# A change to a kernel

A Trainium2 kernel in raw Bass. Each change is traced through the code before it is run; then its result is given, and at the end why.

## The inputs

From the reference program:

~~~python
D_MODEL = 1024
BATCH = 1
SEQ = 256
DEPTH = 1
RWKV_HEADS = 8
RWKV_HD = 64
RWKV_W = RWKV_HEADS * RWKV_HD
DECAY_LORA = 64
ICLR_LORA = 64
VRES_LORA = 32
GATE_LORA = 128
LNX_EPS = 64e-5
SB_HEADS = 8
SB_HD = 64
SB_W = SB_HEADS * SB_HD
SB_BLOCK = 128
MEM_LEN = 256
MEM_HEADS = 4
MEM_HD = 128
MEM_W = MEM_HEADS * MEM_HD
N_BRANCH = 3
BRANCH_W = 512
D_FF = 2816
CONV_W = 3
NORM_EPS = 1e-6
RWKV_SPLITS = (RWKV_W, RWKV_W, RWKV_W, DECAY_LORA, ICLR_LORA, GATE_LORA)
RWKV_COLS = sum(RWKV_SPLITS)
IN_COLS = RWKV_COLS + 3 * SB_W + MEM_W + N_BRANCH * D_MODEL
DEPTH_2 = 2
N_A = DEPTH_2 // 2
N_B = DEPTH_2 - N_A
M_HEADS = 4
M_DQK = 128
M_DV = D_MODEL // M_HEADS
M_CHUNK = 64
M_SPLITS = [M_HEADS * M_DQK, 2 * M_HEADS * M_DQK, 2 * M_HEADS * M_DQK + M_HEADS * M_DV,
            2 * M_HEADS * M_DQK + 2 * M_HEADS * M_DV, 2 * M_HEADS * M_DQK + 2 * M_HEADS * M_DV + M_HEADS]
M_IN = 2 * M_HEADS * M_DQK + 2 * M_HEADS * M_DV + 2 * M_HEADS
A_HEADS = 8
MOBA_TOPK = 3
def setup_inputs(seed=0):
    out = dict(first_inputs(seed))
    for name, value in second_inputs(seed + 1).items():
        if name != "x":
            out[name + "_2"] = value
    return out
def setup_inputs(seed=0):
    import zlib
    import numpy as np
    out = dict(_drawn_inputs(seed))
    spreads = {}
    factors = {'decay_w2': 6.812,
     'iclr_a0': 4.123,
     'k_k': 4.18,
     'k_a': 2.86,
     'lnx_g': 3.355,
     'lnx_b': 8.0,
     'sb_q_norm_g': 6.12,
     'sb_k_norm_g': 5.764,
     'mem_norm_g': 8.0,
     'mem_q_norm_g': 8.0,
     'mem_k_norm_g': 8.0,
     'conv_b': 3.658,
     'a_h_norm_2': 5.182,
     'kv_norm_2': 8.0,
     'k_norm_2': 8.0,
     'b_norm_2': 8.0,
     'b_q_norm_2': 8.0,
     'f_conv_b_2': 6.134}
    for name, (base, spread) in spreads.items():
        noise = np.random.default_rng([zlib.crc32(name.encode()), seed]).standard_normal(out[name].shape)
        drawn = base * np.exp(spread * noise) if base else spread * noise
        out[name] = __import__('jax').numpy.asarray(drawn.astype(out[name].dtype))
    for name, factor in factors.items():
        out[name] = (out[name] * factor).astype(out[name].dtype)
    return out
~~~

## The kernel

This version passes the check below. Parts that the changes do not touch are left out, as marked.

~~~python
from contextlib import ExitStack
import concourse.bass as bass
from concourse import mybir
import numpy as np
F32 = mybir.dt.float32
F32R = mybir.dt.float32r
ALU = mybir.AluOpType
ACT = mybir.ActivationFunctionType
AX = mybir.AxisListType
P = 128
T = 256
TT = T // P
D = 1024
KD = D // P
# ... lines 15 to 19 left out
SLOT = 8
RING = 8
HRING = 4
# ... lines 23 to 30 left out
PCOL, _at = {}, 0
for _n, _k in PARAMS:
    PCOL[_n] = _at
    _at += _k
NPAR = _at
NPAR1 = PCOL["cw0"]
# ... lines 37 to 104 left out
def slot_ends():
    ends, blocks = {}, 0
    for i, n in enumerate(LIN):
# ... lines 108 to 111 left out
        ends[n] = -(-blocks // SLOT)
        if token and n[-1] == "1":
            ends[LIN[i - 1]] = ends[n]
    return ends
# ... lines 116 to 122 stand in the diff
       "mo2", "mo3", "tr0.v", "tr0.b"]
SM += [f"qd{i}" for i in range(16)] + [f"mm{t}" for t in range(TT)]
SM += [f"l0x{g}" for g in range(2)] + [f"l0t{g}" for g in range(2)]
for _l in range(1, 6):
    SM += [f"l{_l}p{g}" for g in range(2)]
    SM += [n for g in range(2) for n in (([f"l{_l}x{g}"] if _l < 5 else []) + [f"l{_l}t{g}"])]
SM += [n for t in range(TT) for n in (f"ut{t}", f"zz{t}")]
for _q in range(4):
    SM += ([f"sa{_q}"] if _q else []) + ([f"st{_q}"] if _q < 3 else [])
SM += ["y0", "y1"] + ["mean0", "mean1", "var0", "var1"]
SM += ["r2", "r3", "gt", "gcol"]
SM += ["mb0", "sc0", "mb1", "sc1", "dn0", "nm0", "mb2", "sc2", "dn1", "nm1", "hn0", "mb3", "sc3",
# ... lines 135 to 139 left out
def program(nc, ins, out):
    ctx = ExitStack()
    with ctx:
        sems = {}
        def sem(name):
            if name not in sems:
                sems[name] = ctx.enter_context(nc.semaphore(name))
            return sems[name]
# ... lines 148 to 152 left out
        def bank(name):
            r, i = unit[name]
            return (psA if r == "A" else psB)[i % 4]
# ... lines 156 to 161 left out
        def freed(name):
            return free(name), unit[name][1] // 4 + 1
# ... lines 164 to 167 left out
        arena2 = ctx.enter_context(nc.sbuf_tensor("arena2", [P, int((ARENA - MID) * KB)], F32))
# ... lines 169 to 179 left out
        ring = [view(4 * i, 1, SLOT * P) for i in range(RING)]
        upper = [view(32 + 4 * i, 1, SLOT * P) for i in range(HRING)]
        con1 = view(48, 1, NCON1)
        par = view(57.75, 1, NPAR)
        assert NCON1 <= 9.75 * KB and NPAR <= 2.75 * KB
        small = view(60.5, 1, 128)
        rstd = view(61, 1, T)
        wgate = view(62, KD, 8)
        HH = view(62.5, KD, T)
        HL = view(70.5, KD, T)
# ... lines 190 to 195 left out
        SG = view(r0, 4, T)
        LC = view(r0 + 4, 4, T)
        AA = view(r0 + 8, 4, T)
# ... lines 199 to 202 left out
        KM = view(r0 + 28, 4, T)
# ... lines 204 to 217 left out
        memH = view(z0 + 8, KD, T)
        tok = view(z0, 8, 512)
        sbqk = view(z1, 8, T)
# ... lines 221 to 239 left out
        xT = view(z1 + 32, KD, T)
# ... lines 241 to 290 left out
        def pcol(name, i=0, rows=P):
            return par[0:rows, PCOL[name] + i:PCOL[name] + i + 1]
        ident, ones, bones = cst("ident"), cst("ones"), cst("bones")
# ... lines 294 to 300 stand in the diff
            row = int(MID * KB) if first else int((ARENA - MID) * KB)
            part_, at = ap.offset // row, ap.offset % row + (0 if first else int(MID * KB))
            for (a, b), place in zip(places, rounded):
                if a * KB <= at < b * KB:
                    w = int((b - a) * KB)
                    return bass.AP(tensor=place, offset=part_ * w + at - int(a * KB),
                                   ap=[[w, ap.ap[0][1]]] + [list(x) for x in ap.ap[1:]])
            raise AssertionError(at / KB)
        def both(x, k):
            a, b = fr(x[0][:, k, :]), fr(x[1][:, k, :])
# ... lines 311 to 313 left out
        def memT(k):
            return mem_half[k // 4][:, k % 4:k % 4 + 1, :]
        def rd(ap):
            return fr(ap).bitcast(F32)
        def bc(ap, n):
            return ap.unsqueeze(1).to_broadcast([ap.shape[0], n, ap.shape[1]])
        def ready(eng, name, n=1):
            eng.wait_ge(sem(name), n)
        def up_loop(eng, body, first, last=None):
            for j in range(4):
                first(j)
# ... lines 325 to 332 left out
        def _(sp):
            nslots = ins["w"].shape[0]
            assert nslots % RING == 0
# ... lines 336 to 345 stand in the diff
                at = []
                for q in (2 * (s - B0), 2 * (s - B0) + 1):
                    m, n = BR[q // 3]
                    h = 3 * (3 * m + ORDER.index(n)) + q % 3
                    at.append((B0 + h // 2) * P * SLOT * P + h % 2 * 512)
                assert at[1] > at[0]
                sp.dma_start(ring[s % RING].rearrange("p (a n) -> p a n", a=2),
                             bass.AP(tensor=ins["w"].tensor, offset=at[0],
                                     ap=[[SLOT * P, P], [at[1] - at[0], 2], [1, 512]]))\
                    .then_inc(sem(f"w{s % RING}"), 16)
            i1 = -(-B1 // RING)
            for s in range(RING, i1 * RING):
                sp.wait_ge(sem("slots_used"), s - RING + 1)
# ... lines 359 to 362 left out
            with sp.Fori(i1, nslots // RING) as i:
                for j in range(RING):
                    sp.wait_ge(sem("slots_used"), i * RING + (j - RING + 1))
                    slot(i, j)
            ready(sp, "x_final", KD)
            sp.dma_start(out, xT).then_inc(sem("stored"), 16)
            sp.wait_ge(sem("stored"), 16)
        @block.tensor
        def _(pe):
            state = {"slot": 0, "blk": 0, "A": 0, "B": 0, "inc": False}
            def mm(o, l, r, start, stop, shared=False):
                ins_ = nc.tensor.matmul(o, l, r, start=start, stop=stop, skip_group_check=shared)
                if state["inc"]:
# ... lines 376 to 385 stand in the diff
                    state["slot"], state["blk"] = s + 1, 0
                c = slice(b * P, (b + n) * P)
                return fr(upper[s % HRING][:, c]), fr(ring[s % RING][:, c])
            def mm3(o, w, x, start, stop, turn=False, shared=False):
                for n, (a, b) in enumerate(((0, 0), (1, 0), (0, 1))):
                    l, m = (x[b], w[a]) if turn else (w[a], x[b])
                    last = mm(o, l, m, start and n == 0, stop and n == 2, shared)
                return last
            def part(x, *at):
                return fr(x[0][at]), fr(x[1][at])
            def open_(name):
                r, i = unit[name]
                assert state[r] == i, (name, i, state[r])
                state[r] += 1
                if i >= 4:
                    pe.wait_ge(free(name), i // 4)
                return bank(name)
            def close(ins_, name):
                ins_.then_inc(full(name)[0], 1)
            def project(names, src, wait=None, nk=KD):
                for n, name in enumerate(names):
# ... lines 407 to 413 stand in the diff
                    close(last, name)
            def mm_sum(o, w, x, k, start, stop):
                mm(o[:, :], w[0], both(x, k), start, False)
                return mm(o[:, 0:T], w[1], fr(x[0][:, k, :]), False, stop)
            def project_sum(names, src, nk=KD, ready_k=None):
                for n, name in enumerate(names):
                    o = open_(name)
                    for k in range(nk):
                        w = weights(1)
# ... lines 423 to 426 left out
            def project_first(name, src, wait, per=1):
# ... lines 428 to 430 left out
                for m in range(2):
# ... lines 432 to 434 left out
                    for k in range(6):
                        if m == 0:
                            ready(pe, wait, k // per + 1)
                        mm3(o[:, m * T:(m + 1) * T], w[m][k], part(src, slice(0, P), k), k == 0 and m == 0, False,
                            shared=True)
                for m in range(2):
                    for k in range(6, KD):
                        if m == 0:
                            ready(pe, wait, k // per + 1)
# ... lines 444 to 448 left out
            def project_tok(names, src, wait=None, ks=range(KD)):
                o = [bank(n) if ks[0] else open_(n) for n in names]
                for k in ks:
                    w = weights(4)
                    if wait:
                        pe.wait_ge(sem(wait), k + 1)
# ... lines 455 to 465 left out
            def reduce_pairs(names, lhs, src, s, n0=0):
                for u, name in enumerate(names):
# ... lines 468 to 470 left out
            H = (HH, HL)
            project(["rw0"], (xgH, xgL), "xg")
            project(["rw1"], (xgH, xgL))
            pe.wait_ge(sem("ld_con"), 16)
            sum_squares("rx", "x", sqx)
            project([f"rw{u}" for u in range(2, 7)], (xgH, xgL))
            sum_squares("rm", "m", sq1)
# ... lines 478 to 484 stand in the diff
                    cs = slice((2 * u + m) * P, (2 * u + m + 1) * P)
                    last = [mm(o[n][:, m * T:(m + 1) * T], lora[64 * n:64 * n + 64, cs],
# ... lines 487 to 493 stand in the diff
                    c = 2 * u + m
# ... lines 495 to 511 stand in the diff
                    w = weights(4)
                    for t in range(TT):
                        ts = slice(t * P, (t + 1) * P)
                        last = mm3(o[t][:, :], w, (fr(memH[:, k, ts]), fr(memT(k)[:, 0, ts])),
# ... lines 516 to 518 left out
            def sb_scores(c):
                o = [open_(f"z{2 * c}"), open_(f"z{2 * c + 1}")]
                if c == 0:
                    ready(pe, "sb_n", 4)
                for n, b in enumerate((0, 64)):
                    mm(o[n][:, 0:T], sbqk[b:b + 64, 4 + c, 0:P], sbqk[b:b + 64, c, :], True, True)
                for n, b in enumerate((0, 64)):
                    close(mm(o[n][:, T:T + P], sbqk[b:b + 64, 4 + c, P:T], sbqk[b:b + 64, c, P:T], True, True),
                          f"z{2 * c + n}")
# ... lines 528 to 532 left out
            def sb_values(c):
# ... lines 534 to 536 left out
                    mm(o[64 * hh:64 * hh + 64, 0:T], sbv[:, 0, c * P + 64 * hh:c * P + 64 * hh + 64],
                       zb[:, 2 * c + hh, 0:T], True, False)
                for hh in range(2):
# ... lines 540 to 556 stand in the diff
            open_("mv1")
            mem_tok(range(2))
            for u, name in enumerate(("mqn0", "mqn1", "mkn0", "mkn1")):
# ... lines 560 to 748 left out
            def ffn(f, rms):
                a0, s0 = unit[f"up{f}.0"][1], state["slot"]
                assert state["blk"] == 0 and state["A"] == a0
                def up(i, j):
                    ai = a0 + j
                    pe.wait_ge(sem(f"freeA{ai % 4}"), i + ai // 4)
                    for m in range(2):
                        s = s0 + 2 * j + m
                        pe.wait_ge(sem("w_rest"), i * 8 + (s + 1))
# ... lines 758 to 764 left out
                def first(j):
# ... lines 766 to 910 left out
        def _(act):
# ... lines 912 to 916 left out
            def split_one(s, use):
                act.wait_ge(sem(f"w{s % RING}"), use * 16)
                A(fr(upper[s % HRING]), ring[s % RING], ACT.Copy).then_inc(sem("w_upper"), 1)
            def split_to(end):
                while split[0] < min(end, nslots):
                    s = split[0]
                    if s >= HRING:
                        ready(act, "slots_used", s - HRING + 1)
                    split_one(s, s // RING + 1)
                    split[0] += 1
            split, nslots = [0], ins["w"].shape[0]
            def take(name):
                if name in SLOT_END:
                    split_to(SLOT_END[name] + 2)
                act.wait_ge(*full(name))
                return bank(name)
# ... lines 933 to 937 left out
            def release(ins_, name):
                ins_.then_inc(free(name), 1)
            def A(o, i, f, **kw):
                return nc.scalar.activation(o, i, f, **kw)
# ... lines 942 to 945 left out
            def gained(tag, g, units, x):
                per = KD // len(units)
                for u, name in enumerate(units):
                    split_to(SLOT_END[name] + 2)
                    ready(act, x, u + 1)
                    for k in range(per * u, per * u + per):
                        A(fr(GX[tag][0][:, k, :]), xT[:, k, :], ACT.Copy, scale=pcol(g, k))\
# ... lines 953 to 955 left out
            def inverse_root(names, dst, n, s, slots=0):
                for u, name in enumerate(names):
                    release(A(dst[:, 2 * u:2 * u + 2, :], take(name)[:, :], ACT.Ln, bias=eps6,
                              scale=1.0 / n), name)
                split_to(slots)
                for u, name in enumerate(names):
# ... lines 962 to 974 stand in the diff
                act.dma_start(mem_half[n], ins["mem"][:, 4 * n:4 * n + 4, :]).then_inc(sem(f"ld_mem{n}"), 16)
            split_to(7)
            act.wait_ge(sem("ld_con"), 16)
            release(A(rstd, take("rx")[:, 0:T], ACT.Sqrt, bias=eps6, scale=1.0 / D), "rx")
            act.dma_start(lora[0:64, 0:512], ins["decay_w2"]).then_inc(sem("ld_lora"), 16)
            act.dma_start(lora[64:128, 0:512], ins["iclr_a2"]).then_inc(sem("ld_lora"), 16)
            act.dma_start(lora[:, 512:1024], ins["gate_g2"]).then_inc(sem("ld_lora"), 16)
            ready(act, "omm")
            split_to(8)
            def shift_own(u):
                act.wait_ge(*freed(f"rw{u}"))
                for m in range(2):
                    c = 2 * u + m
                    A(pb[:, c, :], raw[:, u % 2, m * T:(m + 1) * T], ACT.Copy, scale=omm[:, c:c + 1])\
                        .then_inc(sem("shift1"), 1)
# ... lines 990 to 1000 stand in the diff
            def copy2(name, dst):
                release(A(dst, take(name)[:, :], ACT.Copy), name)
            ready(act, "shift2", 7)
            A(pb[0:64, 12, :], pb[0:64, 12, :], ACT.Tanh).then_inc(sem("lora_in"), 1)
# ... lines 1005 to 1013 stand in the diff
                        last = A(dst[:, c, :], o[:, m * T:(m + 1) * T], ACT.Sigmoid, bias=pcol(b, c))
# ... lines 1015 to 1032 stand in the diff
                A(fr(memH[:, k:k + 1, :]), memT(k), ACT.Copy).then_inc(sem("h_m_upper"), 1)
            copy2("sv0", sbv[:, 0, :])
            copy2("sv1", sbv[:, 1, :])
            inverse_root(("sqn0", "sqn1", "skn0", "skn1"), sqs, 64, "sb_inv", SLOT_END["sv1"] + 3)
            copy2("mq0", mqk[:, 0:2, :])
            copy2("mq1", mqk[:, 2:4, :])
# ... lines 1039 to 1050 left out
                A(zb[:, 4 * f:4 * f + 4, :], zb[:, 4 * f:4 * f + 4, :], ACT.Exp).then_inc(sem("sb_p"), 1)
            def sb_out(c):
                release(A(ys[:, 4 + c, :], take(f"so{c}")[:, 0:T], ACT.Copy), f"so{c}")
# ... lines 1054 to 1059 stand in the diff
            sb_exp(1)
            for u, name in enumerate(("mqn0", "mqn1", "mkn0", "mkn1")):
                release(A(sqm[u], take(name)[:, :].rearrange("p (c n) -> p c n", c=2), ACT.Ln, bias=eps6,
# ... lines 1063 to 1065 left out
            for u, name in enumerate(("mqn0", "mqn1", "mkn0", "mkn1")):
# ... lines 1067 to 1107 left out
            A(fr(YH[:, 4:12, :]), ys[:, 4:12, :], ACT.Copy).then_inc(sem("ys_upper"), 1)
# ... lines 1109 to 1114 left out
            for g in range(2):
                o = take(f"l5t{g}").rearrange("p (i n) -> p i n", i=8)
                A(XT[0:CH, 8 * g:8 * g + 8, 0:CH], o[0:CH], ACT.Copy).then_inc(sem("act_aux"), 1)
# ... lines 1118 to 1125 left out
            def merged_upper(m):
                ready(act, "merged", m + 1)
                A(fr(mgH[:, m, :]), mg[:, m, :], ACT.Copy).then_inc(sem("merged_upper"), 1)
            for u in range(3):
                gate_of(u)
            for u in range(2):
                copy2(f"y{u}", YT[:, 2 * u:2 * u + 2, :])
# ... lines 1133 to 1138 left out
            act.wait_ge(*freed("var1"))
            A(YQ, YQ, ACT.Exp, scale=-0.5).then_inc(sem("y_inv"), 1)
            gate_of(5)
            gate_of(6)
            ready(act, "ys")
            A(fr(YH[:, 0:4, :]), ys[:, 0:4, :], ACT.Copy).then_inc(sem("ys_upper"), 1)
            act.dma_start(xT, ins["x"]).then_inc(sem("ld_x2"), 16)
            for u in range(7, 3 * KD):
                gate_of(u)
                if u > 2 * KD:
                    merged_upper(u - 2 * KD - 1)
            merged_upper(KD - 1)
            def ffn(f, rms_, g, xready):
                gained(f"f{f}", g, [xready[0] + str(u) for u in range(4)], xready[1])
                if f == 0:
                    act.dma_start(con2, ins["con"][:, NCON1:NCON]).then_inc(sem("ld_con2"), 16)
                s0 = SLOT_END[f"up{f}.0"] - 2
                assert split[0] == s0 + 2
                split_to(s0 + 4)
                a0 = unit[f"up{f}.0"][1]
                def first(j):
# ... lines 1160 to 1188 left out
                def last(i, j):
                    up(i, j)
                    ready(act, "act_tail", 2 * f + 1)
                    A(fr(AH[:, UPS - 1, :]), gv[:, j % 2, :], ACT.Copy).then_inc(sem("act_tail"), 1)
# ... lines 1193 to 1196 left out
            for k in range(KD):
                A(wgate[:, k, :], wgate[:, k, :], ACT.Copy, scale=pcol("an", k)).then_inc(sem("wg_n"), 1)
# ... lines 1199 to 1215 left out
            def decay(h):
                ready(act, "e_in", h + 1)
                step(A(ET[:, h % 2, 0:T], ET[:, h % 2, 0:T], ACT.Exp, scale=-1.0, bias=small[:, 88 + h:89 + h]))
                A(ET[:, h % 2, T:T + P], ET[:, h % 2, T:T + P], ACT.Exp, scale=-1.0,
                  bias=small[:, 92 + h:93 + h]).then_inc(sem("e_out"), 1)
# ... lines 1221 to 1231 left out
            def hr_upper(h):
                ready(act, "hr_f", h + 1)
                c = slice(2 * h, 2 * h + 2)
                A(fr(hrH[:, c, :]), hr[:, c, :], ACT.Copy).then_inc(sem("hr_upper"), 1)
# ... lines 1236 to 1239 left out
            A(small[:, 96:97], small[:, 88:89], ACT.Copy).then_inc(free("gcol"), 1)
# ... lines 1241 to 1274 left out
            for x, g in (("q", "bq"), ("k", "kn")):
                A(cosg[x], cst("cos"), ACT.Copy, scale=pcol(g)).then_inc(sem("a_rot"), 1)
                A(rotg[x], cst("rot"), ACT.Copy, scale=pcol(g)).then_inc(sem("a_rot"), 1)
# ... lines 1278 to 1298 left out
            for h in range(9):
# ... lines 1300 to 1303 left out
                if h:
                    o = take(f"ao{h - 1}")[:, 0:T]
                    A(fr(aoH[:, h - 1, :]), o, ACT.Copy).then_inc(sem("ao_upper"), 1)
# ... lines 1307 to 1311 left out
        def _(pool):
            def mul(o, a, b):
                return nc.gpsimd.tensor_tensor(o, a, b, ALU.mult)
            def rest_of(tag, x, upper_, done, n=KD, w=1, k0=0):
                for k in range(k0, n):
                    ready(pool, f"{tag}_upper", k + 1)
                    c = slice(k * w, (k + 1) * w)
                    nc.gpsimd.tensor_tensor(fr(x[:, c, :]), x[:, c, :], rd(upper_[:, c, :]), ALU.subtract)\
                        .then_inc(sem(done), 1)
            def square(tag, dst, src, u):
                c = slice(2 * u, 2 * u + 2)
                mul(dst[:, c, :], src, src).then_inc(sem(f"sq_{tag}"), 1)
                if u:
# ... lines 1325 to 1332 stand in the diff
                square("m", sq1, mem_half[u // 2][:, 2 * u % 4:2 * u % 4 + 2, :], u)
            rest_of("h_x", HL, HH, "h_x")
# ... lines 1335 to 1339 left out
            def sb_square(u, name):
                pool.wait_ge(*freed(name))
                c = slice(2 * u, 2 * u + 2)
                mul(sqs[:, c, :], sbqk[:, c, :], sbqk[:, c, :]).then_inc(sem("sb_sq"), 1)
            sb_square(0, "sq0")
            sb_square(1, "sq1")
            ready(pool, "cum", 4)
            pool.wait_ge(*freed("dl1"))
# ... lines 1348 to 1358 stand in the diff
                mul(sqm[u], mqk[:, c, :], mqk[:, c, :]).then_inc(sem("mem_sq"), 1)
            nc.gpsimd.memset(SG, 0.0).then_inc(sem("zeros"), 1)
            for g in range(4):
# ... lines 1362 to 1364 left out
                for n in range(2):
                    h = slice(n * CH, n * CH + CH)
                    nc.gpsimd.tensor_tensor(LT[h, 4 * g:4 * g + 4, :], quadA[h, 4 * g:4 * g + 4, h],
                                            bc(cst("idc")[h], 4), ALU.add).then_inc(sem("LT"), 1)
# ... lines 1369 to 1431 left out
        def _(dve):
# ... lines 1433 to 1435 left out
                ins_.then_inc(sem("dve_step"), 1)
            def settle():
                dve.wait_ge(sem("dve_step"), own[0])
# ... lines 1439 to 1441 left out
            def split_one(s, done):
                ready(dve, "w_upper", done)
                tt(fr(ring[s % RING]), ring[s % RING], rd(upper[s % HRING]), ALU.subtract)\
                    .then_inc(sem("w_rest"), 1)
            def split_to(end):
                while split[0] < min(end, nslots):
                    split_one(split[0], split[0] + 1)
                    split[0] += 1
            def pump(n=1):
                split_to(min(split[0] + n, PRE))
            split, nslots = [0], ins["w"].shape[0]
            def take(name):
                if name in SLOT_END:
                    split_to(SLOT_END[name] + 2)
                dve.wait_ge(*full(name))
                return bank(name)
            def release(ins_, name):
                ins_.then_inc(free(name), 1)
            V = nc.vector
            def tt(o, a, b, op):
                return V.tensor_tensor(o, a, b, op)
            def stt(o, a, s, b, op0, op1):
                return V.scalar_tensor_tensor(out=o, in0=a, scalar=s, in1=b, op0=op0, op1=op1)
            def norm(tag, name, src, dst, g, sd):
                dve.wait_ge(*freed(name))
                step(V.reciprocal(sd, sd))
                gains(tag, src, dst, g, sd, range(KD))
            def gains(tag, src, dst, g, sd, ks):
# ... lines 1470 to 1483 stand in the diff
            def scaled(u):
                o = take(f"rw{u}")
# ... lines 1486 to 1504 left out
            for u in range(7):
                shifted(u)
                for k in H_AT[u]:
                    stt(HL[:, k, :], xT[:, k, :], pcol("n1", k), rstd, ALU.mult, ALU.mult)\
# ... lines 1509 to 1514 stand in the diff
            r_, k_, v_ = pb[:, 0:4, :], pb[:, 4:8, :], pb[:, 8:12, :]
# ... lines 1516 to 1560 stand in the diff
            V.memset(small[:, 121:122], 0.0).then_inc(sem("bonus_in"), 1)
            def head_norm(inv, dst, tag, g, n0=0):
                for u in range(4):
                    c = slice(2 * u, 2 * u + 2)
                    ready(dve, f"{tag}_inv", n0 + u + 1)
                    stt(dst[:, c, :], dst[:, c, :], g[u], inv[:, c, :], ALU.mult, ALU.mult)\
                        .then_inc(sem(f"{tag}_n"), 1)
            split_to(SLOT_END["sv1"] + 3)
            head_norm(sqs, sbqk, "sb", [pcol("sbq")] * 2 + [pcol("sbk")] * 2)
# ... lines 1570 to 1576 left out
            def soft(f):
# ... lines 1578 to 1580 left out
                stt(eb[:, hs, :], zb[:, hs, :], 0.0, eb[:, hs, :], ALU.max, ALU.add).then_inc(sem("sb_sp"), 1)
# ... lines 1582 to 1643 left out
            tt(fr(ys[:, 4:12, :]), ys[:, 4:12, :], rd(YH[:, 4:12, :]), ALU.subtract).then_inc(sem("ys_split"), 1)
# ... lines 1645 to 1654 left out
            def merge(u):
# ... lines 1656 to 1668 left out
                else:
                    tt(mg[:, m, :], mg[:, m, :], prod, ALU.add).then_inc(sem("merged"), 1)
                    ready(dve, "merged", m + 1)
            ready(dve, "zeros", 2)
            for q in range(4):
# ... lines 1674 to 1681 left out
                if q < 3:
# ... lines 1683 to 1695 left out
                    if q:
                        V.memset(small[:, 122:123], 0.0).then_inc(free(f"st{q}"), 1)
                    else:
                        dve.wait_ge(*freed("st0"))
                    V.memset(small[:, 123:124], 0.0).then_inc(sem("state"), 1)
# ... lines 1701 to 1717 left out
            tt(fr(ys[:, 0:4, :]), ys[:, 0:4, :], rd(YH[:, 0:4, :]), ALU.subtract).then_inc(sem("ys_split"), 1)
            def merged_rest(m):
                ready(dve, "merged_upper", m + 1)
                tt(fr(mg[:, m, :]), mg[:, m, :], rd(mgH[:, m, :]), ALU.subtract).then_inc(sem("merged_rest"), 1)
# ... lines 1722 to 1726 left out
            def residual_sum(names, s, tag=None, g=None):
                for k, name in enumerate(names):
# ... lines 1729 to 1732 left out
                    V.memset(small[:, 125:126], 0.0).then_inc(sem(s), 1)
                    if tag:
                        ready(dve, f"xg_{tag}_upper", k + 1)
                        stt(fr(GX[tag][1][:, k, :]), xT[:, k, :], pcol(g, k), rd(GX[tag][0][:, k, :]),
                            ALU.mult, ALU.subtract).then_inc(sem(f"xg_{tag}"), 1)
            def residual(names, s, tag=None, g=None):
                for u, name in enumerate(names):
                    c = slice(2 * u, 2 * u + 2)
                    step(tt(xT[:, c, :], xT[:, c, :], take(name).rearrange("p (c n) -> p c n", c=2), ALU.add))
                    V.memset(small[:, 124:125], 0.0).then_inc(free(name), 1)
                    V.memset(small[:, 125:126], 0.0).then_inc(sem(s), 1)
                    if tag:
                        for k in (2 * u, 2 * u + 1):
                            ready(dve, f"xg_{tag}_upper", k + 1)
                            stt(fr(GX[tag][1][:, k, :]), xT[:, k, :], pcol(g, k), rd(GX[tag][0][:, k, :]),
                                ALU.mult, ALU.subtract).then_inc(sem(f"xg_{tag}"), 1)
# ... lines 1749 to 1756 left out
            def ffn(f, rms_, g, s, tag, g2):
                a0, s0 = unit[f"up{f}.0"][1], SLOT_END[f"up{f}.0"] - 2
                assert split[0] == s0 + 2
                split_to(s0 + 4)
                def first(j):
# ... lines 1762 to 1774 left out
                    V.memset(small[:, 127:128], 0.0).then_inc(sem("conv"), 1)
                    split_to(s0 + 2 * j + 5)
                def up(i, j):
# ... lines 1778 to 1787 left out
                    V.memset(small[:, 127:128], 0.0).then_inc(sem("conv"), 1)
                    split_one(s0 + 2 * j + 4, i * 8 + (s0 + 2 * j + 5))
                def last(i, j):
# ... lines 1791 to 1796 left out
                    tt(fr(AL[:, UPS - 1, :]), gv[:, j % 2, :], rd(AH[:, UPS - 1, :]), ALU.subtract)\
                        .then_inc(sem("act_ready"), 1)
                up_loop(dve, up, first, last)
                split[0] = s0 + 2 * UPS + 3
                split_to(s0 + 2 * UPS + 4)
                residual_sum([f"down{f}.{m}" for m in range(KD)], s, tag, g2)
            dve.wait_ge(sem("ld_x2"), 16)
            dve.wait_ge(sem("ld_par2"), 16)
            residual([f"wo{u}" for u in range(4)], "x1", "f0", "n2")
            ffn(0, "r2", "n2", "x2", "l", "an")
            dve.wait_ge(sem("ld_con2"), 16)
            split_to(SLOT_END["lq0"] + 3)
            dve.wait_ge(*freed("r3"))
            step(V.reciprocal(rstd, rstd))
            gains("l", xT, HL, "an", rstd, range(4))
            split_to(SLOT_END["lq0"] + 5)
            gains("l", xT, HL, "an", rstd, range(4, KD))
            for n, name in enumerate(("lq0", "lq1", "lk0", "lk1")):
# ... lines 1815 to 1831 left out
            tt(rowG[0:4, :], rowG[0:4, :], rowF[0:4, :], ALU.subtract).then_inc(sem("g_row"), 1)
            ready(dve, "g_row")
            step(V.tensor_tensor_scan(rowM2[0:4, 0:T], cst("one", 4), rowG[0:4, :], 0.0, ALU.mult, ALU.max))
            tt(rowM2[0:4, T:2 * T], rowM2[0:4, 0:T], rowF[0:4, :], ALU.add).then_inc(sem("m_row"), 1)
            def decay_in(h):
# ... lines 1837 to 1841 left out
                tt(ET[:, h % 2, T:T + P], o[:, P:T], cst("posI")[:, 0:P], ALU.add).then_inc(sem("e_in"), 1)
# ... lines 1843 to 1847 left out
            def divided(h):
# ... lines 1849 to 1857 left out
                V.memset(small[:, 117:118], 0.0).then_inc(sem("l_den"), 1)
                V.memset(small[:, 118:119], 0.0).then_inc(free(f"nm{h}"), 1)
# ... lines 1860 to 1917 left out
            def head_scaled(x, dst, n0):
                settle()
                for u in range(4):
                    c = slice(2 * u, 2 * u + 2)
                    ready(dve, "a_inv", n0 + u + 1)
                    tt(dst[:, c, :], dst[:, c, :], asq[x][:, c, :], ALU.mult).then_inc(sem("a_rope"), 1)
# ... lines 1924 to 1966 left out
def kernel(**inputs):
# ... lines 1968 to 1990 left out
    par = np.zeros((P, NPAR), np.float32)
# ... lines 1992 to 2019 left out
    ins = {k[3:]: nc.dram_tensor(k, v.shape, F32, kind="ExternalInput").ap() for k, v in arrays.items()}
# ... lines 2021 to 2024 left out
~~~

## The check

Each version is built for the chip and then run in the instruction-level simulator with its race detector on. The run must end, and the outputs must be finite and agree with the reference within bounds. A version can fail by a data race, a semaphore race, a deadlock, NaN or inf, wrong values, a read of memory that it has not written, or a refusal by the build. The simulator fills memory that was never written with NaN and refuses most reads of bytes that still belong to an earlier tile.

## Change 1, to the kernel above

~~~diff
--- before.py
+++ after.py
@@ -116,7 +116,7 @@
 SLOT_END = slot_ends()
 B0 = SLOT_END["mv1"]
 B1 = B0 + KD * 3 * 12 // SLOT
-SM = (["rx", "rm", "dl0", "al0", "dl1", "al1", "gl0", "gl1", "kn0", "kn1",
+SM = (["rx", "rm", "kn0", "kn1", "dl0", "al0", "dl1", "al1", "gl0", "gl1",
        "sqn0", "sqn1", "skn0", "skn1"] + [f"z{h}" for h in range(8)] + ["bon0", "bon1"]
       + [f"cs{h}" for h in range(8)] + ["mqn0", "mqn1", "mkn0", "mkn1", "so0", "so1", "ms0", "ms1", "so2", "so3"])
 SM += ["mt0", "ms2", "tr1.v", "tr1.b", "mt1", "mo0", "ms3", "tr1.k", "tr1.a", "mt2", "mo1", "tr0.k", "tr0.a", "mt3",
@@ -294,7 +294,8 @@
         eps6, epsln = con1[:, CCOL["eps"][0]:CCOL["eps"][0] + 1], con1[:, CCOL["eps"][0] + 1:CCOL["eps"][0] + 2]
         omm = small[:, 0:14]
         PRE = SLOT_END["mv1"] + 3
-        H_AT = ((), (0,), (1,), (2, 3), (4, 5), (6, 7), ())
+        H_AT = ((), (0, 1), (2, 3), (4, 5), (6, 7), (), ())
+        X_AT = ((0, 2), (2, 4), (4, 8))
         UPS = KF
         def fr(ap):
             first = ap.tensor.name == arena.name
@@ -336,10 +337,13 @@
             def slot(i, j):
                 sp.dma_start(ring[j], ins["w"][bass.ds(i * RING + j, 1), :, :]
                              .rearrange("a p n -> p (a n)")).then_inc(sem(f"w{j}"), 16)
-            slot(0, 0)
-            for n in range(2):
+            for n, name in enumerate(("w0a", "w0")):
                 c = slice(4 * n, 4 * n + 4)
-                sp.dma_start(xT[:, c, :], ins["x"][:, c, :]).then_inc(sem(f"ld_x{n}"), 16)
+                sp.dma_start(ring[0].rearrange("p (a n) -> p a n", a=SLOT)[:, c, :],
+                             ins["w"][0:1, :, :].rearrange("a p (b n) -> p (a b) n", b=SLOT)[:, c, :])\
+                    .then_inc(sem(name), 16)
+            for n, (a, b) in enumerate(X_AT):
+                sp.dma_start(xT[:, a:b, :], ins["x"][:, a:b, :]).then_inc(sem(f"ld_x{n}"), 16)
             for j in range(1, RING):
                 slot(0, j)
             def branch_slot(s):
@@ -376,10 +380,13 @@
                     ins_.then_inc(sem("slots_used"), 1)
                     state["inc"] = False
                 return ins_
-            def weights(n):
+            def weights(n, first=False):
                 s, b = state["slot"], state["blk"]
+                if first:
+                    ready(pe, "w0a_rest")
+                elif b == 0 or s == 0:
+                    pe.wait_ge(sem("w_rest"), s + 1)
                 if b == 0:
-                    pe.wait_ge(sem("w_rest"), s + 1)
                     state["inc"] = s > 0
                 state["blk"] = b + n
                 if state["blk"] == SLOT:
@@ -407,7 +414,7 @@
                     o = open_(name)
                     for m in range(2):
                         for k in range(nk):
-                            w = weights(1)
+                            w = weights(1, first=k < 4 and state["slot"] == 0)
                             if wait and n == 0 and m == 0:
                                 pe.wait_ge(sem(wait), k + 1)
                             last = mm3(o[:, m * T:(m + 1) * T], w, part(src, slice(0, P), k), k == 0, k == nk - 1)
@@ -478,7 +485,7 @@
             project(["sq0", "sq1"], H, "h_x")
             pe.wait_ge(sem("ld_lora"), 48)
             pe.wait_ge(sem("ld_con1"), 16)
-            for u in range(2):
+            def lora_rates(u):
                 o = [open_(f"{n}{u}") for n in ("dl", "al")]
                 ready(pe, "lora_in", 1)
                 for m in range(2):
@@ -487,7 +494,7 @@
                                pb[64 * n:64 * n + 64, 12, :], True, True) for n in range(2)]
                 close(last[0], f"dl{u}")
                 close(last[1], f"al{u}")
-            for u in range(2):
+            def lora_gate(u):
                 o = open_(f"gl{u}")
                 ready(pe, "lora_in", 2)
                 for m in range(2):
@@ -495,17 +502,29 @@
                     last = mm(o[:, m * T:(m + 1) * T], lora[:, 512 + c * P:512 + (c + 1) * P],
                               pb[:, 13, :], True, True)
                 close(last, f"gl{u}")
+            def project_half(name, x, m):
+                o = open_(name) if m == 0 else bank(name)
+                for k in range(KD):
+                    last = mm3(o[:, m * T:(m + 1) * T], weights(1), part(x, slice(0, P), k), k == 0, k == KD - 1)
+                if m:
+                    close(last, name)
             reduce_pairs(["kn0", "kn1"], bones, BN, "kk_sq")
-            def project_mem(name, wait):
-                o = open_(name)
-                for m in range(2):
-                    for k in range(KD):
-                        w = weights(1)
-                        if wait and m == 0:
-                            ready(pe, "h_m", k + 1)
-                        last = mm3(o[:, m * T:(m + 1) * T], w, (fr(memH[:, k, :]), fr(memT(k)[:, 0, :])),
-                                   k == 0, k == KD - 1)
-                close(last, name)
+            lora_rates(0)
+            project_half("sk0", H, 0)
+            lora_rates(1)
+            lora_gate(0)
+            lora_gate(1)
+            project_half("sk0", H, 1)
+            def project_mem(name, wait, m):
+                o = bank(name) if m else open_(name)
+                for k in range(KD):
+                    w = weights(1)
+                    if wait and m == 0:
+                        ready(pe, "h_m", k + 1)
+                    last = mm3(o[:, m * T:(m + 1) * T], w, (fr(memH[:, k, :]), fr(memT(k)[:, 0, :])),
+                               k == 0, k == KD - 1)
+                if m:
+                    close(last, name)
             def mem_tok(ks):
                 o = [bank(n) for n in ("mv0", "mv1")]
                 for k in ks:
@@ -540,17 +559,21 @@
                     last = mm(o[64 * hh:64 * hh + 64, P:T], sbv[:, 1, c * P + 64 * hh:c * P + 64 * hh + 64],
                               zb[:, 2 * c + hh, T:T + P], False, True)
                 close(last, f"so{c}")
-            project(["sk0", "sk1"], H)
+            project(["sk1"], H)
             project_tok(["sv0", "sv1"], H)
             reduce_pairs(["sqn0", "sqn1", "skn0", "skn1"], bones, sqs, "sb_sq")
             project(["mq0", "mq1"], H)
-            for c in range(4):
-                sb_scores(c)
-            project_mem("mk0", True)
+            sb_scores(0)
+            sb_scores(1)
+            project_mem("mk0", True, 0)
+            sb_scores(2)
+            sb_scores(3)
+            project_mem("mk0", True, 1)
             reduce_pairs(["bon0", "bon1"], bones, BN, "bonus_in")
             for h in range(4):
                 sb_sums(h)
-            project_mem("mk1", False)
+            project_mem("mk1", False, 0)
+            project_mem("mk1", False, 1)
             for h in range(4, 8):
                 sb_sums(h)
             open_("mv0")
@@ -962,13 +985,18 @@
                     act.wait_ge(*freed(name))
                     c = dst[:, 2 * u:2 * u + 2, :]
                     A(c, c, ACT.Exp, scale=-0.5).then_inc(sem(s), 1)
+            act.dma_start(par[:, 0:NPAR1], ins["par"][:, 0:NPAR1]).then_inc(sem("ld_par"), 16)
+            ready(act, "warm")
+            A(small[:, 126:127], small[:, 126:127], ACT.Copy).then_inc(sem("warm"), 1)
+            act.wait_ge(sem("w0a"), 16)
+            A(fr(upper[0][:, 0:512]), ring[0][:, 0:512], ACT.Copy).then_inc(sem("w0a_upper"), 1)
+            act.wait_ge(sem("w0"), 16)
+            A(fr(upper[0][:, 512:1024]), ring[0][:, 512:1024], ACT.Copy).then_inc(sem("w_upper"), 1)
+            split[0] = 1
             act.dma_start(con1[:, 0:NCON0], ins["con"][:, 0:NCON0]).then_inc(sem("ld_con"), 16)
-            act.dma_start(par[:, 0:NPAR1], ins["par"][:, 0:NPAR1]).then_inc(sem("ld_par"), 16)
             act.wait_ge(sem("ld_par"), 16)
-            act.wait_ge(sem("w0"), 16)
-            split_to(1)
             for k in range(KD):
-                act.wait_ge(sem(f"ld_x{k // 4}"), 16)
+                act.wait_ge(sem(f"ld_x{[k >= b for a, b in X_AT].index(False)}"), 16)
                 A(fr(xgH[:, k, :]), xT[:, k, :], ACT.Copy, scale=pcol("n1", k)).then_inc(sem("xg_upper"), 1)
             split_to(6)
             for n in range(2):
@@ -990,11 +1018,12 @@
             for u in range(7):
                 split_to(min(SLOT_END[f"rw{u}"] + 4, 16))
                 shift_own(u)
-                for k in H_AT[u]:
+                for k in H_AT[u - 1] if u else ():
                     ready(act, "h_x_f", k + 1)
                     A(fr(HH[:, k, :]), HL[:, k, :], ACT.Copy).then_inc(sem("h_x_upper"), 1)
                 if u == 3:
                     act.dma_start(con1[:, NCON0:NCON1], ins["con"][:, NCON0:NCON1]).then_inc(sem("ld_con1"), 16)
+            split_to(18)
             act.dma_start(wgate, ins["wg"]).then_inc(sem("ld_wg"), 16)
             act.dma_start(par[:, NPAR1:NPAR], ins["par"][:, NPAR1:NPAR]).then_inc(sem("ld_par2"), 16)
             release(A(rstdm, take("rm")[:, 0:T], ACT.Sqrt, bias=eps6, scale=1.0 / D), "rm")
@@ -1005,9 +1034,8 @@
             A(pb[:, 13, :], pb[:, 13, :], ACT.Sigmoid).then_inc(sem("lora_in"), 1)
             copy2("sq0", sbqk[:, 0:2, :])
             copy2("sq1", sbqk[:, 2:4, :])
-            split_to(21)
-            for name, dst, b in (("dl", SG, "w0"), ("al", AA, "a0")):
-                for u in range(2):
+            def rates(u):
+                for name, dst, b in (("dl", SG, "w0"), ("al", AA, "a0")):
                     o = take(f"{name}{u}")
                     for m in range(2):
                         c = 2 * u + m
@@ -1015,18 +1043,23 @@
                         if m == 0:
                             last.then_inc(sem("act_aux"), 1)
                     release(last, f"{name}{u}")
+            rates(0)
+            split_to(21)
+            rates(1)
             copy2("gl0", GT[:, 0:2, :])
             copy2("gl1", GT[:, 2:4, :])
+            split_to(22)
             ready(act, "kk_max", 2)
             step(A(KM, KM, ACT.Ln))
             A(KM, KM, ACT.Exp, scale=-0.5).then_inc(sem("kk_inv"), 1)
-            copy2("sk0", sbqk[:, 4:6, :])
-            split_to(SLOT_END["sk1"] + 1)
+            split_to(23)
             ready(act, "cum", 4)
             step(A(GG, LC, ACT.Exp, scale=-DECAY))
             ready(act, "cum_prev")
             A(LC, LC, ACT.Exp, scale=DECAY).then_inc(sem("decays"), 1)
             A(SG, SG, ACT.Exp, scale=-DECAY).then_inc(sem("decays"), 1)
+            copy2("sk0", sbqk[:, 4:6, :])
+            split_to(24)
             copy2("sk1", sbqk[:, 6:8, :])
             for k in range(KD):
                 ready(act, "h_m_f", k + 1)
@@ -1054,6 +1087,7 @@
             soft_log(0)
             soft_log(1)
             copy2("mk0", mqk[:, 4:6, :])
+            split_to(SLOT_END["mk1"] + 2)
             sb_exp(0)
             copy2("mk1", mqk[:, 6:8, :])
             split_to(SLOT_END["mv1"])
@@ -1325,8 +1359,10 @@
                     ready(pool, f"sq_{tag}", 2 * u)
                     nc.gpsimd.tensor_tensor(dst[:, 0:2, :], dst[:, 0:2, :], dst[:, c, :], ALU.add)\
                         .then_inc(sem(f"sq_{tag}"), 1)
+            for n in range(len(X_AT)):
+                pool.wait_ge(sem(f"ld_x{n}"), 16)
+            ready(pool, "xg", KD)
             for u in range(4):
-                pool.wait_ge(sem(f"ld_x{u // 2}"), 16)
                 square("x", sqx, xT[:, 2 * u:2 * u + 2, :], u)
             for u in range(4):
                 pool.wait_ge(sem(f"ld_mem{u // 2}"), 16)
@@ -1348,11 +1384,11 @@
             nc.gpsimd.tensor_tensor(SG, LC, SG, ALU.subtract).then_inc(sem("cum_prev"), 1)
             sb_square(2, "sk0")
             sb_square(3, "sk1")
+            ready(pool, "fm", 3)
             for k in range(KD):
                 ready(pool, "h_m_upper", k + 1)
                 nc.gpsimd.tensor_tensor(fr(memT(k)), memT(k), rd(memH[:, k:k + 1, :]), ALU.subtract)\
                     .then_inc(sem("h_m"), 1)
-            ready(pool, "fm", 3)
             for u, name in enumerate(("mq0", "mq1", "mk0", "mk1")):
                 pool.wait_ge(*freed(name))
                 c = slice(2 * u, 2 * u + 2)
@@ -1470,14 +1506,21 @@
                 for k in ks:
                     stt(dst[:, k, :], src[:, k, :], pcol(g, k), sd, ALU.mult, ALU.mult)\
                         .then_inc(sem(f"h_{tag}_f"), 1)
+            V.memset(small[:, 126:127], 0.0).then_inc(sem("warm"), 1)
+            ready(dve, "w0a_upper")
+            tt(fr(ring[0][:, 0:512]), ring[0][:, 0:512], rd(upper[0][:, 0:512]), ALU.subtract)\
+                .then_inc(sem("w0a_rest"), 1)
+            ready(dve, "w_upper")
+            tt(fr(ring[0][:, 512:1024]), ring[0][:, 512:1024], rd(upper[0][:, 512:1024]), ALU.subtract)\
+                .then_inc(sem("w_rest"), 1)
+            split[0] = 1
             dve.wait_ge(sem("ld_par"), 16)
-            V.tensor_scalar(omm, par[:, PCOL["mu"]:PCOL["mu"] + 14], -1.0, 1.0, ALU.mult, ALU.add)\
-                .then_inc(sem("omm"), 1)
-            split_to(1)
             for k in range(KD):
                 ready(dve, "xg_upper", k + 1)
                 stt(fr(xgL[:, k, :]), xT[:, k, :], pcol("n1", k), rd(xgH[:, k, :]), ALU.mult, ALU.subtract)\
                     .then_inc(sem("xg"), 1)
+            V.tensor_scalar(omm, par[:, PCOL["mu"]:PCOL["mu"] + 14], -1.0, 1.0, ALU.mult, ALU.add)\
+                .then_inc(sem("omm"), 1)
             split_to(7)
             dve.wait_ge(*freed("rx"))
             step(V.reciprocal(rstd, rstd))
@@ -1509,6 +1552,7 @@
                         .then_inc(sem("h_x_f"), 1)
                 if u < 5:
                     scaled(u + 2)
+            split_to(18)
             settle()
             ready(dve, "shift2", 7)
             dve.wait_ge(sem("ld_con1"), 16)
@@ -1516,45 +1560,44 @@
             for c in range(4):
                 V.tensor_scalar(K1[:, c, :], k_[:, c, :], pcol("kk", c), None, ALU.mult)\
                     .then_inc(sem("kk_in"), 1)
-            split_to(18)
             dve.wait_ge(*freed("rm"))
             step(V.reciprocal(rstdm, rstdm))
+            split_to(20)
             for k in range(KD):
                 stt(memT(k)[:, 0, :], memT(k)[:, 0, :], pcol("mg", k), rstdm, ALU.mult, ALU.mult)\
                     .then_inc(sem("h_m_f"), 1)
+            for u in range(2):
+                release(V.tensor_scalar(KM[:, 2 * u:2 * u + 2, :], take(f"kn{u}").rearrange("p (c n) -> p c n", c=2),
+                                        1e-24, None, ALU.max), f"kn{u}")
+                dve.wait_ge(*freed(f"kn{u}"))
+                V.memset(small[:, 116:117], 0.0).then_inc(sem("kk_max"), 1)
             split_to(21)
             dve.wait_ge(*freed("dl1"))
             for c in range(4):
                 V.tensor_tensor_scan(LC[:, c, :], cst("scan"), SG[:, c, :], 0.0, ALU.mult, ALU.add)\
                     .then_inc(sem("cum"), 1)
-            for u in range(2):
-                release(V.tensor_scalar(KM[:, 2 * u:2 * u + 2, :], take(f"kn{u}").rearrange("p (c n) -> p c n", c=2),
-                                        1e-24, None, ALU.max), f"kn{u}")
-                dve.wait_ge(*freed(f"kn{u}"))
-                V.memset(small[:, 116:117], 0.0).then_inc(sem("kk_max"), 1)
-            split_to(SLOT_END["sk0"] + 1)
+            split_to(22)
             ready(dve, "kk_inv")
             step(tt(K1, K1, KM, ALU.mult))
-            split_to(SLOT_END["sk0"] + 2)
+            split_to(23)
             dve.wait_ge(*freed("al1"))
             ready(dve, "decays", 2)
             mark(tt(AR[:, 0:4, :], K1, SG, ALU.mult))
-            pump()
+            split_to(24)
             settle()
             mark(tt(K1, K1, AA, ALU.mult))
             tt(AR[:, 4:8, :], r_, GG, ALU.mult).then_inc(sem("fm"), 1)
-            pump()
+            split_to(25)
             settle()
             tt(K1, K1, LC, ALU.mult).then_inc(sem("fm"), 1)
             for c in range(4):
                 mark(V.tensor_scalar(AA[:, c, :], AA[:, c, :], -1.0, pcol("ka", c), ALU.add, ALU.mult))
-            pump()
+            split_to(26)
             settle()
-            pump(2)
             step(stt(KM, AA, 1.0, k_, ALU.add, ALU.mult))
             for c in range(4):
                 mark(stt(BN[:, c, :], r_[:, c, :], pcol("rk", c), KM[:, c, :], ALU.mult, ALU.mult))
-            pump()
+            split_to(27)
             settle()
             tt(LC, KM, LC, ALU.mult).then_inc(sem("fm"), 1)
             V.memset(small[:, 120:121], 0.0).then_inc(sem("bonus_in"), 1)
~~~

### Trace

1. Inventory, in diff order.
 - SM: `kn0`, `kn1` move ahead of `dl0..gl1` in the second bank ring.
 - `H_AT` regrouped; new `X_AT` has three ranges of `xT`.
 - SP: slot 0 loads in two halves, on `w0a` and `w0`; `xT` loads in three pieces, on `ld_x0`, `ld_x1`, `ld_x2`.
 - PE: `weights(n, first)`; `project` passes `first`; the lora block, `sk0`, `mk0`, `mk1` are cut into pieces and reordered.
 - ACT: warm-up on `small[:,126:127]`, slot 0 split in halves, a new `ld_x` index, shifted `H_AT`, moved splits, `rates(u)`, later `sk0` copy.
 - Pool: waits for all `ld_x` and `xg`; `fm` wait moved before the `memT` loop.
 - DVE: warm memset, slot 0 halves, `omm` later, `kk_max` before the scan, fixed split targets.

2. Slot 0 halves. SP writes blocks 0-3 with `w0a` and 4-7 with `w0`, each by 16. ACT waits `w0a` 16, writes `upper[0][:, 0:512]`, increments `w0a_upper`; it then waits `w0` 16 and increments `w_upper` to 1. DVE follows with `w0a_rest` and `w_rest` 1. Both set `split[0] = 1`, so the next shared split is slot 1 with `w_upper` 2. Later use of ring 0 is `w0` at 32, because only the second half counts on `w0`. The counts agree.

3. Does PE read a half too early? In `project(["rw0"])` with m=0, k=0..3 waits `w0a_rest` and k=4..7 has `first` false and s=0, so it waits `w_rest` 1. After k=7 the slot is 1; m=1, k=0 has b=0 and waits `w_rest` 2. `first` is false there because `state["slot"]` is 1. The middle and last trips use the ordinary path. Each read follows its writer.

4. Warm-up: DVE memset of column 126 raises `warm` to 1, ACT waits for 1, copies the column onto itself and raises it to 2. The read is of written bytes. Later users of column 126, if any, are in left-out lines.

5. Bank order. The second ring now runs rx 0, rm 1, kn0 2, kn1 3, dl0 4, al0 5, dl1 6, al1 7, gl0 8, gl1 9. PE opens kn0, kn1, then dl0/al0, dl1/al1, gl0, gl1: the same order, so the assert in `open_` holds. dl1 needs kn0 freed. DVE frees it after `split_to(20)`; does ACT reach `w_upper` 20 by then? The rw units take slots 0-13, sq0 14-15, sq1 16-17, so `take("sq1")` splits to 20. Its last slot 19 needs `slots_used` 16, given by the first matmul of slot 16. No circle.

6. The following splits. ACT slot 20 needs `slots_used` 17, slot 21 needs 18 (the start of sk0's first half), slot 22 needs 19 (sk0's second half, after gl1). gl0 reuses dl0's bank and gl1 al0's, both released in `rates(0)`. DVE's `split_to(22)` precedes `kk_inv`, and `kk_max` was already sent. ACT's slot 23 needs `slots_used` 20, which PE reaches with `w_rest` 21. DVE's 25 to 27 are fed by ACT's `take("sv0")`, which splits to 28. Its slot 27 needs `slots_used` 24, and PE's slot 24 needs only `w_rest` 25, which DVE gives when `w_upper` is 25. No deadlock appears here.

7. Pool: `ready(pool, "fm", 3)` now precedes `h_m`. The third `fm` is DVE's `tt(LC, KM, LC)`, which waits on no `h_m`; PE's `mk0` comes later. `sb_square(2)` and `(3)` stand before that wait, so `skn0` and `skn1` are not held. This closes.

8. `mk0` and `mk1`: the m=0 half opens and the m=1 half takes `bank(name)`, with `close` only after m=1. `sb_scores(2)` between them uses the other ring, released by the softmax path, not by `mk0`. `sk0` has the same form. The accumulation of each half starts with its own k=0. The m=0 half is complete before the m=1 clear, so no partial sum is lost.

9. The three-piece load of `xT`. The loop `for n, (a, b) in enumerate(X_AT)` runs n=0 (0:2), n=1 (2:4), n=2 (4:8), each with `.then_inc(sem(f"ld_x{n}"), 16)`. ACT's index gives k=0,1 → 0; k=2,3 → 1; k=4..7 → 2, which are the right pieces. Who else carries the name `ld_x2`? Later ACT has `act.dma_start(xT, ins["x"]).then_inc(sem("ld_x2"), 16)`, and DVE has `dve.wait_ge(sem("ld_x2"), 16)` before `residual([f"wo{u}" ...], "x1", ...)`. `sem(name)` returns one semaphore per name, so both loads share one counter.

10. Values. Before the change the counter was 0 until the reload, so 16 meant that `xT` had landed again. Now the third first-phase piece takes it to 16 at the start and the reload takes it to 32. No printed wait asks for 32. DVE's wait of 16 passes at once, whether the reload has landed or not.

11. Does another line order the reload before DVE's access? The DMA is issued after ACT's `ready(act, "ys")`, and later ACT instructions (`gate_of`, `merged_upper`) follow its issue only. The Trainium skill's DMA page states that the full completion increment is what shows the data has landed; a later instruction on the issuing queue shows no such thing. `ld_par2` is a separate earlier load. `residual` does `tt(xT[:, c, :], xT[:, c, :], take(name)..., ALU.add)`: it reads and writes the bytes that the reload writes. `take("wo0")` follows PE work, which rests on merged data and not on the reload. So the DMA write and DVE's access are unordered.

12. Which class does this take? Are the two increments of `ld_x2` themselves unordered? ACT waits `ld_x2` 16 at k=4 before issuing the reload much later, so SP's increment always comes first. The wait for 16 therefore always meets SP's one; it merely guards nothing. What is left open is the memory access on `xT`. In practice the transfer may well land in time, since many gate instructions lie between, so values could come out right, but the race detector looks at order.

13. Weighing: the split counts, banks and halves close. The reused name `ld_x2` leaves the reload of `xT` unordered with the first `residual` on every schedule. The forecast is a data race on `xT`; a semaphore race is the nearer alternative, because one counter serves two queues, with wrong values less likely.

Verdict before the run: it fails with a data race (chance of passing: 4 in 100).

### Result

The version failed with a data race.

~~~text
RaceCondition: Single-core race (core 0)
READ(arena2) without proper synchronization with prior op WRITE(arena2) that updates ld_x2 to 32, but this READ only waited on ld_x2 >= 16. The prior op is SDMA packets on HWDGE queue of Activation (qActDynamicHW) engines 0,1,2,3,4,5,6,7,8,9,10,11,12,13,14,15 (#10 on engine 0).
Prior Instruction I-8527 : ACT DMACopy out=[dt.float32@arena2_set+22528:[[25984, 128], [1, 2048]]] in=[dt.float32@in_x_set:[[2048, 128], [1, 2048]]] queue=qActDynamicHW mode=Copy oob_is_err=True cce_op=AluOpType.bypass single_packet=False ant_dge_precooked=True  update:S[ld_x2]+=16
Current Instruction I-11655 : DVE TensorTensor wait:S[fullA3]>=11 out=[dt.float32@arena2_set+22528:[[25984, 128], [1, 512]]] in=[dt.float32@arena2_set+22528:[[25984, 128], [1, 512]], dt.float32@psA3_set:[[512, 128], [1, 512]]] op=AluOpType.add  update:S[dve_step]++1
~~~

## Trying a fix

Steps 9 to 11 found this fault. The message's S[ld_x2] at 32 is the reload I-8527 on top of the third early piece's 16; I-11655 is the first residual's add, which waited for 16 only. The reload needs a semaphore name of its own, on both its printed lines.

~~~diff
--- before.py
+++ after.py
@@ -1177,5 +1177,5 @@
             ready(act, "ys")
             A(fr(YH[:, 0:4, :]), ys[:, 0:4, :], ACT.Copy).then_inc(sem("ys_upper"), 1)
-            act.dma_start(xT, ins["x"]).then_inc(sem("ld_x2"), 16)
+            act.dma_start(xT, ins["x"]).then_inc(sem("ld_xr"), 16)
             for u in range(7, 3 * KD):
                 gate_of(u)
@@ -1844,5 +1844,5 @@
                 split_to(s0 + 2 * UPS + 4)
                 residual_sum([f"down{f}.{m}" for m in range(KD)], s, tag, g2)
-            dve.wait_ge(sem("ld_x2"), 16)
+            dve.wait_ge(sem("ld_xr"), 16)
             dve.wait_ge(sem("ld_par2"), 16)
             residual([f"wo{u}" for u in range(4)], "x1", "f0", "n2")
~~~

The counter ld_xr starts at 0 and only the reload raises it, so DVE's wait for 16 again orders the residual after the landed data. ld_x2 stays at 16 for ACT and Pool. One more semaphore is taken, which may meet the limit, and a left-out line could still use the old name. A second fault in the reordered splits could have been hidden, but the run got as far as the residual, so most of the changed part has already run. Chance of passing: 88 in 100.

The patched version passed the check.

The pass confirms that giving the reload and DVE's wait the name `ld_xr` closes the race. This cures the fault: the count again comes from the reload alone. The three-piece load and the rest of the change stay, and only one more semaphore is used. The code shows no other printed use of `ld_x2` that needs mending. The patched version was not run on a chip.

## Why change 1 failed

The rule that decides the case comes from the code's `sem(name)` and the wait's count: a wait for a count orders only the increments that the count cannot be reached without. Before the change the opening loads used only `ld_x0` and `ld_x1`, so 16 on `ld_x2` could come from the reload alone, and that protected the `xT` lines. A chip loses the same guarantee: the Trainium skill's DMA page says that only the full completion increment shows that the data has landed. No run shows whether the transfer would finish first in practice.

The trace in hindsight. The forecast before the first run was right, and steps 9 to 11 decided it. The counts in steps 5 and 6 recount correctly: slot 19 needs `slots_used` 16, slot 22 needs 19, and `take("sv0")` splits to 28. Step 11's remark on `take("wo0")` leaned on left-out lines; the message confirms that the wait on `fullA3` gave no such order. Step 4 left later users of column 126 open. The patched version keeps the slot 0 halves, bank order, splits and `mk0` halves, so its pass closes those doubts for the simulator.

To carry over. When a change adds trips to a loop that builds semaphore names such as `f"ld_x{n}"`, check each new name against every other semaphore name in the kernel, written out or built, and recount the waits on any counter that now has two sources.
